# A change to a kernel

A Trainium2 kernel in Tile for eight cores. Each change is traced through the code before it is run; then its result is given, and at the end why.

## The inputs

From the reference program:

~~~python
D_MODEL = 1024
BATCH = 1
SEQ = 256
DEPTH = 2
CTX_LEN = 256
GRID_W = 64
N_MOD = 9
D_FF = 2816
NORM_EPS = 1e-6
RWKV_HEAD = 64
D_RWKV = 3 * D_MODEL // 4
RWKV_HEADS = D_RWKV // RWKV_HEAD
DECAY_RANK = 64
ICLR_RANK = 64
GATE_RANK = 128
DECAY_SCALE = 0.606531
GN_EPS = 64e-5
D_FOURIER = D_MODEL // 4
FOURIER_GROUPS = 4
FOURIER_GROUP = D_FOURIER // FOURIER_GROUPS
D_A_IN = 3 * D_RWKV + DECAY_RANK + ICLR_RANK + GATE_RANK
D_EVEN_IN = D_A_IN + D_FOURIER
D_MIX_EVEN = D_RWKV + D_FOURIER
D_CONV = 3 * D_MODEL // 4
CONV_WIDTH = 31
POOL_WIDTHS = (2, 4, 8, 16)
D_POOL = D_MODEL // 4
POOL_GROUP = D_POOL // len(POOL_WIDTHS)
D_ODD_IN = 2 * D_CONV + D_POOL
D_MIX_ODD = D_CONV + D_POOL
kernel_name = 'hybrid_rwkv7_fnet_conformer_pool_dit'
~~~

The reference program's inputs, by name, type and shape, before any split over the cores:

~~~text
x: bfloat16 [1, 256, 1024]
c: bfloat16 [1, 1024]
ctx: bfloat16 [1, 256, 1024]
c_ctx: bfloat16 [1024]
ada_w: bfloat16 [2, 1024, 9216]
ada_b: bfloat16 [2, 9216]
norm_g: bfloat16 [2, 3, 1024]
ffn1_w_gu: bfloat16 [2, 1024, 5632]
ffn1_w_down: bfloat16 [2, 2816, 1024]
ffn2_w_gu: bfloat16 [2, 1024, 5632]
ffn2_w_down: bfloat16 [2, 2816, 1024]
e_w_in: bfloat16 [1, 1024, 2816]
e_mu: bfloat16 [1, 2560]
e_w0: bfloat16 [1, 2, 768]
e_w_up: bfloat16 [1, 2, 64, 768]
e_a0: bfloat16 [1, 2, 768]
e_a_up: bfloat16 [1, 2, 64, 768]
e_g_up: bfloat16 [1, 128, 768]
e_k_k: bfloat16 [1, 768]
e_k_a: bfloat16 [1, 768]
e_r_k: bfloat16 [1, 768]
e_gn_w: bfloat16 [1, 768]
e_gn_b: bfloat16 [1, 768]
e_w_out: bfloat16 [1, 1024, 1024]
o_w_in: bfloat16 [1, 1024, 1792]
o_conv_w: bfloat16 [1, 31, 768]
o_conv_b: bfloat16 [1, 768]
o_cnorm_g: bfloat16 [1, 768]
o_pool_w: bfloat16 [1, 4, 64, 64]
o_pool_scale: bfloat16 [1, 256]
o_w_out: bfloat16 [1, 1024, 1024]
final_g: bfloat16 [1024]
~~~

## The kernel

This version passes the check below. Parts that the changes do not touch are left out, as marked.

~~~python
import numpy as np
import ml_dtypes
import concourse.bass as bass
from concourse import mybir
AX = ("core_a", "core_b", "hbm")
G8 = [list(range(8))]
BF = mybir.dt.bfloat16
F32 = mybir.dt.float32
U16 = mybir.dt.uint16
ALU = mybir.AluOpType
ACT = mybir.ActivationFunctionType
MUL, ADD, SUB, MAX = ALU.mult, ALU.add, ALU.subtract, ALU.max
def input_shard_spec():
    return {
        "x": (None, None, AX),
        "ctx": (None, None, AX),
        "norm_g": (None, None, AX),
        "final_g": (AX,),
        "ffn1_w_down": (None, AX, None),
        "ffn2_w_down": (None, AX, None),
        "o_conv_b": (None, AX),
        "o_conv_w": (None, None, AX),
# ... lines 23 to 30 left out
    def put(name, a):
        off[name] = sum(c.shape[1] for c in cols)
        cols.append(np.asarray(a, np.float32).reshape(128, -1))
# ... lines 34 to 62 left out
def _pool_table():
    out = np.zeros((4, 128, 512), np.float32)
    n = 256
    for gi, w in enumerate((2, 4, 8, 16)):
        m = np.zeros((n, n))
        for t in range(n):
            lo, hi = max(t - w // 2, 0), min(t + (w - 1 - w // 2), n - 1)
            m[lo:hi + 1, t] += 1.0 / (hi - lo + 1)
            m[t, t] -= 1.0
        out[gi] = m.reshape(2, 128, n).transpose(1, 0, 2).reshape(128, 512)
    return out.astype(ml_dtypes.bfloat16)
def _core_table():
    out = np.zeros((8, 128, 2), np.float32)
    out[:6, :, 0] = 1.0
    out[6:, :, 1] = 1.0
    return out
def kernel(tc, ins, outs):
    nc = tc.nc
    V, S, PE, GP = nc.vector, nc.scalar, nc.tensor, nc.gpsimd
# ... lines 82 to 85 left out
    with tc.tile_pool(name="sb", bufs=1) as sb, \
            tc.tile_pool(name="wk", bufs=2) as wk, \
            tc.tile_pool(name="pm", bufs=4, space=bass.MemoryType.PSUM) as pm, \
            tc.tile_pool(name="px", bufs=3, space=bass.MemoryType.PSUM) as px:
        cnt = [0]
        cur = [sb]
        GLOBAL = {"ada", "gu", "dn", "ag262", "ag132", "ag256", "a2a256", "a2a128", "snd256", "snd128", "g", "sg", "u", "act256", "act128", "rb", "dg", "sq", "bb",
                  "h0", "h1", "red", "rs", "pay262", "pay132", "hl", "gb", "xt"}
        slp = [None]
        LATE = {"gg", "bon", "b1", "bg", "gw", "fab", "sgt", "sgb", "yn", "yn2"}
        def T(shape, dt=BF, name="t"):
            cnt[0] += 1
            return cur[0].tile(shape, dt, name="%s_%d" % (name, cnt[0]))
        def W(shape, dt=BF, tag="w", bufs=2, pool=None):
            cnt[0] += 1
            if pool is not None:
                return pool.tile(shape, dt, name="%s_%d" % (tag, cnt[0]), tag=tag, bufs=bufs)
            pool = wk if tag in GLOBAL else slp[0] if tag in LATE else cur[0]
            return pool.tile(shape, dt, name="%s_%d" % (tag, cnt[0]), tag=tag, bufs=bufs)
        def MM():
            cnt[0] += 1
            return pm.tile([128, 512], F32, name="mm_%d" % cnt[0], tag="mm")
        def AU():
            cnt[0] += 1
            return px.tile([128, 512], F32, name="au_%d" % cnt[0], tag="au")
        pid = nc.sync.partition_id()
        hc = pid % 6
        last = {}
        def D(out, in_, after=None):
            i = nc.sync.dma_start(out=out, in_=in_)
            for a in ([] if after is None else [after]):
                tc.add_manual_dep(i.ins, a.ins.name,
                                  mybir.DependencyInfo(mybir.DependencyClass.Sync, mybir.DependencyReason.DATA),
                                  reason="bulk load behind an exchange")
            return i
        cst = T([128, carr.shape[1]], BF, "cst")
        def C(name, n=128):
            return cst[:, coff[name]:coff[name] + n]
# ... lines 124 to 136 left out
        def warm(n, after=None):
            ps = AU()
            for _ in range(n):
                m = PE.matmul(ps[:], lhsT=zt[:], rhs=zt[:].unsqueeze(1).to_broadcast([128, 4, 128]), start=True, stop=True)
                if after is not None:
                    tc.add_manual_dep(m.ins, after.ins.name, mybir.DependencyInfo(mybir.DependencyClass.NoSync, mybir.DependencyReason.DATA),
                                      reason="issue order")
        NV = 80
# ... lines 145 to 147 left out
        def vec(eng, name, src, n=1, p0=0, p1=128, after=None):
            vcol[name] = nv[0]
            i = eng.dma_start(out=vb[p0:p1, nv[0]:nv[0] + n], in_=src, allow_slow_non_contiguous=True)
            if after is not None:
                tc.add_manual_dep(i.ins, after.ins.name,
                                  mybir.DependencyInfo(mybir.DependencyClass.Sync, mybir.DependencyReason.DATA),
                                  reason="small load behind an exchange")
            nv[0] += n
        def col(ap):
            return ap.unsqueeze(1)
        def vv(name, i=0):
            return vf[:, vcol[name] + i:vcol[name] + i + 1]
        vcol["ab0"], vcol["ab1"], vcol["ng"] = 0, 9, 18
        nv[0] = 24
        ada = {}
        def load_ada(l, js, after=None):
            for j in js:
                ada[l, j] = W([128, 8, 128], BF, "ada", 5)
                D(ada[l, j][:], ins["ada_w"][l, :, bass.ds(j * 1024 + pid * 128, 128)].rearrange("(p k) c -> p k c", p=128), after)
# ... lines 167 to 173 left out
        def load_gu(name, l, after=None, w=None, qs=(0, 1)):
            if w is None:
                w = W([128, 8, 704], BF, "gu", 2)
            for q in qs:
                D(w[:, :, q * 352:(q + 1) * 352],
                  ins[name][l, :, bass.ds(q * 2816 + pid * 352, 352)].rearrange("(k p) c -> p k c", p=128), after)
            return w
        def load_dn(name, l, after=None):
            w = W([128, 3, 1024], BF, "dn", 2)
            D(w[:, 0:2, :], ins[name][l, 0:256, :].rearrange("(k p) c -> p k c", p=128), after)
            D(w[0:96, 2, :], ins[name][l, 256:352, :], after)
            return w
        gu0 = load_gu("ffn1_w_gu", 0)
        ow = T([128, 8, 256], BF, "ow")
# ... lines 188 to 192 left out
        mx = tc.alloc_tile_pool(name="mx", bufs=1)
        ewp = tc.alloc_tile_pool(name="ewp", bufs=1)
        ew = ewp.tile([128, 8, 768], BF, name="ew")
        wuw = mx.tile([128, 2, 128], BF, name="wuw")
        wua = mx.tile([128, 2, 128], BF, name="wua")
        gup = mx.tile([128, 128], BF, name="gup")
        ewo = mx.tile([128, 8, 128], BF, name="ewo")
        xww = mx.tile([128, 2, 256], BF, name="xww")
# ... lines 201 to 204 left out
        def load_ew(i, o, after=None):
            D(ew[:, :, 128 * i:128 * (i + 1)], ewin[:, bass.ds(o, 128)].rearrange("(k p) c -> p k c", p=128), after)
        def loads_b(after):
            D(cst[:, 256:], cdram[:, 256:], after)
            load_ada(0, (4, 3), after)
            D(ew[:, :, 384:640], ewin[:, 2304:2560].rearrange("(k p) c -> p k c", p=128), after)
            load_ew(1, hc * 128 + 768, after)
            load_ew(2, hc * 128 + 1536, after)
        def loads_vec(after):
            mu0 = ins["e_mu"][0]
            Q = nc.sync
            vec(Q, "mu_r", mu0[0:2304].rearrange("(j c) -> c j", j=3)[bass.ds(hc * 128, 128), :], 3, after=after)
            vec(Q, "mu_wg", mu0[2304:2560].rearrange("(j p) -> p j", p=128), 2, after=after)
            vec(Q, "a0", ins["e_a0"][0].rearrange("d c -> c d")[bass.ds(hc * 128, 128), :], 2, after=after)
            for nm in ("e_k_k", "e_k_a", "e_r_k", "e_gn_w", "e_gn_b"):
                vec(Q, nm, col(ins[nm][0][bass.ds(hc * 128, 128)]), after=after)
            for d in range(2):
                D(wuw[0:64, d, :], ins["e_w_up"][0, d, :, bass.ds(hc * 128, 128)], after)
                D(wuw[64:65, d, :], ins["e_w0"][0, d:d + 1, bass.ds(hc * 128, 128)], after)
                D(wua[64:128, d, :], ins["e_a_up"][0, d, :, bass.ds(hc * 128, 128)], after)
        def loads_c(after):
            load_ew(0, hc * 128, after)
            D(gup[:], ins["e_g_up"][0, :, bass.ds(hc * 128, 128)], after)
            load_ew(5, 2560 + (pid % 2) * 128, after)
            D(cm[:], mdram[bass.ds(pid, 1), :, :].rearrange("o p c -> p (o c)"), after)
            Q = nc.sync
            vec(Q, "final_g", col(ins["final_g"][:]), after=after)
            vec(Q, "cb", col(ins["o_conv_b"][0]), 1, 0, 96, after=after)
            vec(Q, "cg", col(ins["o_cnorm_g"][0]), 1, 0, 96, after=after)
            vec(Q, "ps", col(ins["o_pool_scale"][0]), 1, 96, 128, after=after)
            vec(Q, "cw", ins["o_conv_w"][0].rearrange("w c -> c w"), 31, 0, 96, after=after)
# ... lines 236 to 244 left out
        def order(inst, after):
            tc.add_manual_dep(inst.ins, after.ins.name,
                              mybir.DependencyInfo(mybir.DependencyClass.NoSync, mybir.DependencyReason.DATA),
                              reason="issue order")
        def do_mod(l, j, after=None):
            ps = AU()
            for k in range(8):
                m = PE.matmul(ps[:, 0:2], lhsT=ada[l, j][:, k, :], rhs=csil[:, k, :], start=(k == 0), stop=(k == 7))
                if after is not None:
                    order(m, after)
            V.tensor_scalar(mod[:, l, j, :], ps[:, 0:2], vv("ab%d" % l, j), None, op0=ADD)
            if j % 3 == 1:
                V.tensor_scalar(gsc[:, l, j // 3, :], mod[:, l, j, :], 1.0, vv("ng", 3 * l + j // 3), op0=ADD, op1=MUL)
            if j % 3 == 2:
                V.tensor_scalar(gate[:, l, j // 3, :], mod[:, l, j, :], 0.5 if j != 5 else 1.0, None, op0=MUL)
        ps = AU()
        PE.matmul(ps[:, 0:24], lhsT=vr[:], rhs=cst[0:24, coff["ident"]:coff["ident"] + 24], start=True, stop=True)
        V.tensor_copy(vf[:, 0:24], ps[:, 0:24])
# ... lines 263 to 265 left out
        for s in (1, 0):
            ps = AU()
            for q in range(2):
                PE.matmul(ps[:, q * 128:(q + 1) * 128], lhsT=xt[s][:, q, :], rhs=C("ident"), start=True, stop=True)
            h[s] = W([128, 256], F32, "h%d" % s, 3 - s)
            V.tensor_copy(h[s][:], ps[:, 0:256])
        NT = {0: 256, 1: 256, 2: 128, 3: 128}
        hcur = {}
        pays = {}
        def hv(s):
            return hcur[s] if s > 0 else h[0][:]
        def stats(src, dst, np_=128, eps=1024e-6 / 8):
            sq = W([128, 256], BF, "sq")
            nt = src.shape[-1]
            if np_ < 128:
                V.memset(sq[:], 0.0)
            S.activation(sq[0:np_, 0:nt], src, ACT.Square)
            ps = AU()
            nq = nt // 128
            for q in range(nq):
                PE.matmul(ps[:, q:q + 1], lhsT=sq[:, q * 128:(q + 1) * 128], rhs=C("ones", 1), start=True, stop=True)
            return V.tensor_scalar(dst, ps[:, 0:nq], eps, None, op0=ADD)
        def allgather(pay, w, stream):
            if w == 256:
                ag = W([128, 8, 262], BF, "ag262", 2)[:, :, 0:256]
            else:
                ag = W([128, 8, w], BF, "ag%d" % w, {262: 2, 132: 3, 130: 2}.get(w, 1))[:]
            with tc.collective(replica_groups=G8, shared_outs=[ag], sems=1, stream=stream) as cc:
                inc = cc.remote_dma_broadcast_einops(ag.bitcast(U16), pay[:].bitcast(U16), remote_sem=cc.sems[0], repeat="R p f -> S p R f")
                last["trig"] = cc.last_trigger
                cc.wait_inc(cc.sems[0], inc, acquire=[ag])
            return ag
        def alltoall(src, stream, nt, after=None):
            if nt == 256:
                ag = W([128, 8, 262], BF, "ag262", 2)[:, :, 0:256]
            else:
                ag = W([128, 8, nt], BF, "a2a%d" % nt, 2)[:]
            with tc.collective(replica_groups=G8, shared_outs=[ag], sems=1, stream=stream) as cc:
                inc = cc.remote_dma_broadcast_einops(ag, src[:], remote_sem=cc.sems[0], rearrange="R p S f -> S p R f")
                last["trig"] = cc.last_trigger
                if after is not None:
                    order(cc.last_trigger, after)
                cc.wait_inc(cc.sems[0], inc, acquire=[ag])
            return ag
        def norm_send(s, l, n):
            nt, ms = NT[s], int(s == 1)
            w = nt + 2 + nt // 64
            pay = W([128, w], BF, "pay%d" % w, 3)
            src = hv(s)
            V.tensor_scalar(pay[:, 0:nt], src, gsc[:, l, n, ms:ms + 1], None, op0=MUL)
            V.tensor_copy(pay[:, nt:nt + 1], mod[:, l, 3 * n, ms:ms + 1])
            V.memset(pay[:, nt + 1:nt + 2], 0.0)
            last["pay%d" % s] = stats(src, pay[:, nt + 2:w].bitcast(F32))
            return allgather(pay, w, "s%d" % s)
        def rstd_tok(st):
            nq = st.shape[-1]
            red = W([128, 2], F32, "red")
            last["red"] = V.reduce_sum(red[:, 0:nq], st.rearrange("p r t -> p t r"), axis=mybir.AxisListType.X)
            rs = W([128, 2], F32, "rs")
            GP.tensor_tensor(rs[:, 0:nq], red[:, 0:nq], nhalf[:, 0:nq], op=ALU.pow)
            return rs
        def rstd_bcast(st, nch):
            nq = st.shape[-1]
            rs = rstd_tok(st)
            hl = W([128, 2, 2], BF, "hl")
            V.tensor_scalar(hl[:, 0, 0:nq], rs[:, 0:nq], float(np.sqrt(nch)), None, op0=MUL)
            V.scalar_tensor_tensor(hl[:, 1, 0:nq], rs[:, 0:nq], float(np.sqrt(nch)), hl[:, 0, 0:nq], op0=MUL, op1=SUB)
            ps = AU()
            for q in range(nq):
                for e in range(2):
                    PE.matmul(ps[:, q * 128:(q + 1) * 128], lhsT=hl[:, e, q:q + 1].to_broadcast([128, 128]), rhs=C("ident"),
                              start=(e == 0), stop=(e == 1))
            rb = W([128, 256], F32, "rb", 3)
            S.copy(rb[:, 0:nq * 128], ps[:, 0:nq * 128])
            return rb
        MT = ((0, 128), (128, 128), (256, 96))
        def ffn(s, l, n, gu, dn, hn, bbs=None, own=True, split=False):
            nt, ms = NT[s], int(s == 1)
            ag = pays[s]
            act = W([128, 3, nt], BF, "act%d" % nt, 2)
            rb = None
            ev = []
            for i, (m0, mn) in enumerate(MT):
                pg = MM()
                pu = MM() if nt == 256 else pg
                uo = 0 if nt == 256 else 256
                nw = nt + 1 if own else nt
                for q, ps, o in ((0, pg, 0), (1, pu, uo)):
                    for k in range(8):
                        last["gu%d" % s] = PE.matmul(ps[0:mn, o:o + nw], lhsT=gu[:, k, q * 352 + m0:q * 352 + m0 + mn], rhs=ag[:, k, 0:nw],
                                                     start=(k == 0), stop=(k == 7))
                ev.append((i, mn, pg, pu, uo))
                if nt == 128 and i == 0:
                    continue
                if rb is None:
                    rb = rstd_bcast(ag[:, :, nt + 2:].bitcast(F32), 1024)
                    last["red%d" % s] = last["red"]
                for i_, mn_, pg_, pu_, uo_ in ev:
                    if own:
                        bb = W([128, 2], F32, "bb", 8)
                        bbs.append(bb)
                        V.tensor_scalar(bb[0:mn_, 0:1], pg_[0:mn_, nt:nt + 1], 1.0, None, op0=MUL)
                        V.tensor_copy(bb[0:mn_, 1:2], pu_[0:mn_, uo_ + nt:uo_ + nt + 1])
                    bb = bbs[i_]
                    g = W([128, 256], F32, "g", 2)[0:mn_, 0:nt]
                    u = W([128, 256], F32, "u", 2)[0:mn_, 0:nt]
                    sg = W([128, 256], F32, "sg", 2)[0:mn_, 0:nt]
                    V.tensor_tensor(g, pg_[0:mn_, 0:nt], rb[0:mn_, 0:nt], op=MUL)
                    V.tensor_tensor(u, pu_[0:mn_, uo_:uo_ + nt], rb[0:mn_, 0:nt], op=MUL)
                    last["silu"] = S.activation(sg, g, ACT.Silu, bias=bb[0:mn_, 0:1])
                    V.scalar_tensor_tensor(act[0:mn_, i_, :], u, bb[0:mn_, 1:2], sg, op0=ADD, op1=MUL)
                ev = []
                if split and i == 1:
                    yield
            yield
            snd = W([128, 8, nt], BF, "snd%d" % nt, 1 if nt == 256 else 2)
            per = 512 // nt
            nb = 8 // per
            def evac(m2, ps):
                dst = snd[:, m2 * per:m2 * per + per, :].rearrange("p a b -> p (a b)")
                if m2 % 2 == 0:
                    S.copy(dst, ps[:])
                else:
                    last["dve"] = last["snd%d" % s] = V.tensor_copy(dst, ps[:])
            def down(ps, m2, e, i):
                m = m2 * per + e
                m0, mn = MT[i]
                last["dn%d" % s] = PE.matmul(ps[:, e * nt:(e + 1) * nt], lhsT=dn[0:mn, i, m * 128:(m + 1) * 128], rhs=act[0:mn, i, :],
                                             start=(i == 0 and (e == 0 or nt == 256)), stop=(i == 2), skip_group_check=(nt == 128))
            if nt == 256:
                for m2 in range(nb):
                    ps = MM()
                    for e in range(per):
                        for i in range(3):
                            down(ps, m2, e, i)
                    evac(m2, ps)
                    if m2 == nb // 2 - 1:
                        yield
            else:
                pss = [MM() for _ in range(nb)]
                for i in range(2):
                    for m2 in range(nb):
                        for e in range(per):
                            down(pss[m2], m2, e, i)
                yield
                for m2 in range(nb):
                    for e in range(per):
                        down(pss[m2], m2, e, 2)
                    evac(m2, pss[m2])
            rc = alltoall(snd, "s%d" % s, nt)
            yield
            ps = AU()
            for k in range(8):
                PE.matmul(ps[:, 0:nt], lhsT=C("ident"), rhs=rc[:, k, :], start=(k == 0), stop=(k == 7))
            o = hn[:] if s < 2 else hn[:, (s - 2) * 128:(s - 1) * 128]
            V.scalar_tensor_tensor(o, ps[:, 0:nt], gate[:, l, n, ms:ms + 1], hcur[s], op0=MUL, op1=ADD)
            hcur[s] = o
            yield
        PEQ = {mybir.EngineType.PE}
        def step(g, k=1):
            for _ in range(k):
                next(g)
        def send(s, l, n):
            pays[s] = norm_send(s, l, n)
        def set_halves():
            hcur[2], hcur[3] = h[0][:, 0:128], h[0][:, 128:256]
        def ffn_chain(stages, mods=(), hook=None, fill=lambda: None):
            set_halves()
            gens = []
            hn = None
            for l, n, gu, dn in stages:
                hn = W([128, 256], F32, "h0", 3)
                bbs = []
                gens.append((ffn(2, l, n, gu, dn, hn, bbs=bbs), ffn(3, l, n, gu, dn, hn, bbs=bbs, own=False)))
            for s in (2, 3):
                send(s, *stages[0][0:2])
            warm(8)
            step(gens[0][0])
            for i, (a, b) in enumerate(gens):
                nxt = i + 1 < len(gens)
                step(a, 2)
                fill()
                step(b)
                if not nxt and hook is not None:
                    hook(last["red3"])
                step(a)
                step(b)
                if nxt:
                    send(2, *stages[i + 1][0:2])
                    fill()
                step(b)
                fill()
                for j in (mods[i] if i < len(mods) else ()):
                    do_mod(*j)
                if nxt:
                    step(gens[i + 1][0])
                step(b)
                if nxt:
                    send(3, *stages[i + 1][0:2])
                    fill()
            h[0] = hn
        def outproj(pay, w, gcol, s, l):
            ag = allgather(pay, 256, "s%d" % s)
            warm(14)
            ps = AU()
            for k in range(8):
                PE.matmul(ps[:, 0:256], lhsT=w[:, k, :], rhs=ag[:, k, :], start=(k == 0), stop=(k == 7))
            hn = W([128, 256], F32, "h%d" % s, 3 - s)
            V.scalar_tensor_tensor(hn[:], ps[:, 0:256], gcol, h[s][:], op0=MUL, op1=ADD)
            h[s] = hn
        half_ka = T([128, 4], F32, "half_ka")
        ha0 = T([128, 2], F32, "ha0")
        mus = T([128, 5, 2], F32, "mus")
        rkb = T([128, 128], BF, "rkb")
        dm = ewp.tile([128, 5, 2, 128], BF, name="dm")
        def mixer_consts():
            order(V.tensor_copy(hm[:], C("hm", 2)), last["pay1"])
            order(V.tensor_copy(vf[:, 24:36], vb[:, 24:36]), last["pay1"])
            V.tensor_scalar(half_ka[:, 0:1], vv("e_k_a"), 0.5, None, op0=MUL)
            V.tensor_scalar(half_ka[:, 1:2], vv("e_k_a"), -0.5, 1.0, op0=MUL, op1=ADD)
            V.tensor_scalar(ha0[:], vf[:, vcol["a0"]:vcol["a0"] + 2], 0.5, None, op0=MUL)
            m5 = vf[:, vcol["mu_r"]:vcol["mu_r"] + 5]
            V.tensor_scalar(mus[:, :, 0], m5, -1.0, 1.0, op0=MUL, op1=ADD)
            V.tensor_scalar(mus[:, :, 1], m5, 0.5, None, op0=MUL)
            V.tensor_scalar(rkb[:], C("blk"), vv("e_r_k"), None, op0=MUL)
            for mi in (3, 1, 2, 0, 4):
                for e in range(2):
                    S.activation(dm[:, mi, e, :], C("ident"), ACT.Copy, scale=mus[:, mi, e:e + 1])
        def proj_mm(ag, w0):
            ps = MM()
            for k in range(8):
                last["proj0"] = PE.matmul(ps[:, 0:257], lhsT=ew[:, k, w0:w0 + 128], rhs=ag[:, k, 0:257], start=(k == 0), stop=(k == 7))
            return ps
        def proj_post(ps, rb, mi, th=None):
            bb = W([128, 1], F32, "zb", 3, pool=ewp)
            V.tensor_copy(bb[:], ps[:, 256:257])
            z = T([128, 256], BF, "z")
            if mi is None:
                t0 = W([128, 256], F32, "zt", 1, pool=ewp)
                V.tensor_tensor(t0[:], ps[:, 0:256], rb[:], op=MUL)
                S.activation(z[:], t0[:], ACT.Identity, bias=bb[:])
                return z
            zp = W([128, 258], BF, "zp", 3, pool=ewp)
            V.tensor_tensor(zp[:, 1:257], ps[:, 0:256], rb[:], op=MUL)
            V.tensor_scalar(zp[:, 0:258:257], ps[:, 256:257].to_broadcast([128, 2]), -1.0, None, op0=MUL)
            p2 = AU()
            PE.matmul(p2[:, 0:256], lhsT=dm[:, mi, 0, :], rhs=zp[:, 1:257], start=True, stop=False)
            PE.matmul(p2[:, 0:256], lhsT=dm[:, mi, 1, :], rhs=zp[:, 0:256], start=False, stop=False)
            PE.matmul(p2[:, 0:256], lhsT=dm[:, mi, 1, :], rhs=zp[:, 2:258], start=False, stop=True)
            if th is not None:
                S.activation(th, p2[0:64, 0:256], ACT.Tanh, bias=bb[0:64])
            S.activation(z[:], p2[:, 0:256], ACT.Identity, bias=bb[:])
            return z
        def proj(ag, rb, w0, mi):
            return proj_post(proj_mm(ag, w0), rb, mi)
        def rsq_heads(sq, scale, lo, tag):
            ps = AU()
            for q in range(2):
                PE.matmul(ps[:, 2 * q:2 * q + 2], lhsT=sq[:, q * 128:(q + 1) * 128], rhs=C("hm", 2), start=True, stop=True)
            t = W([128, 4], F32, tag + "a", 2)
            V.tensor_scalar(t[:], ps[:, 0:4], scale, lo, op0=MUL, op1=(MAX if scale == 1.0 else ADD))
            t2 = W([128, 4], F32, tag + "b", 2)
            GP.tensor_tensor(t2[:], t[:], nhalf[:], op=ALU.pow)
            wx = W([128, 4, 64], BF, tag + "w", 2)
            V.tensor_copy(wx[:], t2[:].unsqueeze(2).to_broadcast([128, 4, 64]))
            po = AU()
            for q in range(2):
                PE.matmul(po[:, q * 128:(q + 1) * 128], lhsT=wx[:, 2 * q:2 * q + 2, :].rearrange("p h x -> p (h x)"), rhs=C("ident"), start=True, stop=True)
            return po
        def features(s, f):
            lat = s == 0
            ag = pays[s]
            pz = [proj_mm(ag, 384), proj_mm(ag, 128)]
            rb = rstd_bcast(ag[:, :, 258:262].bitcast(F32), 1024)
            yield
            wad = proj_post(pz[0], rb, 3, xww[0:64, s, :])
            k = proj_post(pz[1], rb, 1)
            yield
            pw_ = MM()
            for q in range(2):
                PE.matmul(pw_[:, q * 256:(q + 1) * 256], lhsT=xww[:, s, q * 128:(q + 1) * 128], rhs=wuw[:].rearrange("p d c -> p (d c)"), start=True, stop=True)
            thw = W([128, 2, 2, 128], BF, "thw", 1, pool=ewp)
            S.activation(thw[:].rearrange("p q d c -> p (q d c)"), pw_[:], ACT.Tanh, scale=0.5)
            yield
            pcs = MM()
            for d in range(2):
                for q in range(2):
                    o = pcs[:, d * 256 + q * 128:d * 256 + q * 128 + 128]
                    PE.matmul(o, lhsT=thw[:, q, d, :], rhs=C("mi%d" % d), start=True, stop=False)
                    PE.matmul(o, lhsT=C("ones"), rhs=C("mi%d" % d), start=False, stop=True)
            LS = -0.3032655
            we = T([128, 2, 4, 66], BF, "we")
# ... lines 558 to 566 left out
            f["wcs"] = wcs
            yield
            kkr = W([128, 256], BF, "kkr", 1, pool=ewp)
            V.tensor_scalar(kkr[:], k[:], vv("e_k_k"), None, op0=MUL)
            sq = W([128, 256], BF, "kksq", 1, pool=ewp)
            V.tensor_tensor(sq[:], kkr[:], kkr[:], op=MUL)
            prn = rsq_heads(sq, 1.0, 1e-24, "rn")
            yield
            pa_ = MM()
            for d in range(2):
                PE.matmul(pa_[:, d * 256:(d + 1) * 256], lhsT=wua[:, d, :], rhs=wad[:], start=True, stop=True)
# ... lines 578 to 592 left out
            def b2(t):
                return t[:].unsqueeze(1).to_broadcast([128, 2, 256])
# ... lines 595 to 610 left out
            def v5(a):
                return a.rearrange("p (c t) -> p c t", t=64)
# ... lines 613 to 651 left out
        def scan_group(s, d, f, X, Y, res):
            lat = s == 0
            P_ = slp[0] if lat else mx
# ... lines 655 to 664 left out
            def bc(m, n):
                return m.unsqueeze(1).to_broadcast([128, n, 128])
            def cc(name, n):
                return C(name, 64).unsqueeze(1).to_broadcast([128, n, 64])
            def unit64(out, o, lhsT, rhs):
                for c in range(2):
                    r_ = slice(c * 64, c * 64 + 64)
                    m = PE.matmul(out[r_, o:o + rhs.shape[-1]], lhsT=lhsT[r_], rhs=rhs[r_], start=True, stop=True)
                return m
# ... lines 674 to 716 left out
            for l in range(2, 7):
# ... lines 718 to 735 left out
                if l == 2 and lat:
                    for src, dst in ((qx, ff), (kx, ee)):
                        ps = MM()
                        for b in range(2):
                            sl = slice(b * 128, (b + 1) * 128)
                            PE.matmul(ps[:, b * 256:(b + 1) * 256], lhsT=src[:, d, sl], rhs=pr[:, d, 2:4, sl], start=True, stop=True)
                        V.tensor_tensor(dst[:].rearrange("p b h t -> p (b h) t"), ps[:].rearrange("p (g t) -> p g t", t=128), bc(C("mi%d" % d), 4), op=MUL)
            ps = MM()
            for u in range(4):
                last["tt%d" % s] = unit64(ps, u * 128, tt[:, u, :], pb[:, u, :])
# ... lines 746 to 749 left out
            V.tensor_scalar(he[:].rearrange("p b (h x) -> p (b h) x", h=2), p4[:, :, 64:128], -1.0, None, op0=MUL)
            yield
            phi = W([128, 4, 128], BF, "phi", 2, pool=P_)
            for b in range(2):
                pp = MM()
                PE.matmul(pp[:, 0:256], lhsT=C("ident"), rhs=bc(C("ident"), 2), start=True, stop=False)
                PE.matmul(pp[:, 0:256], lhsT=ge[:, b, :], rhs=kqe[:, b, :, 1, :], start=False, stop=True)
                S.copy(phi[:, 2 * b:2 * b + 2, :].rearrange("p c x -> p (c x)"), pp[:, 0:256])
            if lat:
                rft = W([128, 2, 128], BF, "rft", 2, pool=P_)
                ps = MM()
                for b in range(2):
                    PE.matmul(ps[:, b * 256:(b + 1) * 256], lhsT=ge[:, b, :], rhs=ff[:, b, :, :], start=True, stop=True)
# ... lines 763 to 766 left out
                for b in range(2):
                    yo = Y[:].rearrange("p (h t) -> p h t", h=2)[:, :, b * 128:(b + 1) * 128]
                    PE.matmul(yo, lhsT=ve[b][:], rhs=ee[:, b, :, :], start=False, stop=False, skip_group_check=True)
                    PE.matmul(yo, lhsT=he[:, b, :], rhs=ff[:, b, :, :], start=False, stop=False, skip_group_check=True)
            yield
            gh = last["tt%d" % s]
            X = X[d] if lat else None
            for ci in (range(4) if d == 0 else range(3, -1, -1)):
                b, c = divmod(ci, 2)
                if lat:
                    PE.matmul(Y[:].rearrange("p (h t) -> p h t", h=2)[:, :, ci * 64:(ci + 1) * 64], lhsT=X[:],
                              rhs=rft[:, b, c * 64:c * 64 + 64].unsqueeze(1).to_broadcast([128, 2, 64]),
                              start=False, stop=False, skip_group_check=True)
                    if ci == (3 if d == 0 else 0):
                        break
                ps = AU()
                order(PE.matmul(ps[:, 0:128], lhsT=kqe[:, b, c, 0, :], rhs=ve[b][:], start=True, stop=False), last.get("rec%d" % d, gh))
                PE.matmul(ps[:, 0:128], lhsT=kqe[:, b, c, 1, :], rhs=he[:, b, :], start=False, stop=(X is None))
                if X is not None:
                    last["rec%d" % d] = PE.matmul(ps[:, 0:128], lhsT=phi[:, ci, :], rhs=X[:], start=False, stop=True)
                Xn = W([128, 128], BF, "X%d" % d, 3, pool=P_)
                V.scalar_tensor_tensor(Xn[:], ps[:, 0:128], f["wcs"][:, d, ci, :], C("blk"), op0=MUL, op1=MUL)
                X = Xn
                yield
            res[d] = X
        def lockstep(gens):
            gens = list(gens)
            while gens:
                for g_ in list(gens):
                    try:
                        next(g_)
                    except StopIteration:
                        gens.remove(g_)
        def fourier(u):
            ab = W([128, 2, 256], BF, "fab", 1)
            for tt in range(2):
                ps = AU()
                PE.matmul(ps[:, 0:256], lhsT=u[:, tt * 128:(tt + 1) * 128], rhs=C("fc", 256), start=True, stop=True)
                S.copy(ab[:, tt, :], ps[:, 0:256])
            ps = AU()
            i = 0
            for tt in range(2):
                for q, nm in ((0, "ct"), (1, "st")):
                    PE.matmul(ps[:, 0:256], lhsT=ab[:, tt, q * 128:(q + 1) * 128], rhs=C("%s%d" % (nm, tt), 256), start=(i == 0), stop=(i == 3))
                    i += 1
            return ps
        w_od = {}
        def hook_ctx(after):
            pass
        def hook_lat(after):
            load_ada(0, (2,), after)
            dn0.append(load_dn("ffn1_w_down", 0, after))
            loads_b(after)
        def loads_d(after):
            D(ewo[:], ins["e_w_out"][0, :, bass.ds(pid * 128, 128)].rearrange("(k p) c -> p k c", p=128), after)
            load_ada(0, (5, 6, 7, 8), after)
            w_od["gu1"] = load_gu("ffn2_w_gu", 0, after)
            w_od["dn1"] = load_dn("ffn2_w_down", 0, after)
            w_od["gu2"] = load_gu("ffn1_w_gu", 1, after)
            w_od["dn2"] = load_dn("ffn1_w_down", 1, after)
            D(ow[:, :, 0:96],owin[:, bass.ds(pid * 96, 96)].rearrange("(k p) c -> p k c", p=128))
            D(ow[:, :, 96:192],owin[:, bass.ds(768 + pid * 96, 96)].rearrange("(k p) c -> p k c", p=128))
            D(ow[:, :, 192:256],
                             owin[:, bass.ds(1536 + (pid // 2) * 64, 64)].rearrange("(k p) c -> p k c", p=128))
            D(owo[0:96, :, :],ins["o_w_out"][0, 0:768, bass.ds(pid * 128, 128)].rearrange("(k p) c -> p k c", p=96))
            D(owo[96:128, :, :],ins["o_w_out"][0, 768:1024, bass.ds(pid * 128, 128)].rearrange("(k p) c -> p k c", p=32))
            D(pw[0:64, 96:128],ins["o_pool_w"][0, bass.ds(pid // 2, 1), :, bass.ds((pid % 2) * 32, 32)].rearrange("o c d -> (o c) d"))
            D(pbm[:],pdram[bass.ds(pid // 2, 1), :, :].rearrange("o p (a t) -> p (o a) t", a=2))
            load_ada(1, (0, 1, 2), after)
        dn0 = []
        def ffn_pair():
            hcur[1] = h[1][:]
            set_halves()
            for s in (1, 2, 3):
                send(s, 0, 0)
            hook_lat(last["pay3"])
            h1n = W([128, 256], F32, "h1", 2)
            h0n = W([128, 256], F32, "h0", 3)
            bbs = []
            c = ffn(1, 0, 0, gu0, dn0[0], h1n, bbs=[])
            a = ffn(2, 0, 0, gu0, dn0[0], h0n, bbs=bbs)
            b = ffn(3, 0, 0, gu0, dn0[0], h0n, bbs=bbs, own=False, split=True)
            step(c)
            step(a)
            for j in (2, 4, 3):
                do_mod(0, j)
            step(c, 2)
            loads_vec(last["snd1"])
            step(b)
            step(c)
            send(1, 0, 1)
            mixer_consts()
            step(b)
            order(S.activation(warmth[:], warmth[:], ACT.Exp), last["silu"])
            step(a, 2)
            step(b, 2)
            loads_c(last["snd3"])
            cur[0] = mx
            step(fc)
            step(a)
            step(b)
            step(fc)
            h[0] = h0n
            pays[0] = norm_send(0, 0, 1)
            loads_d(last["pay0"])
        f_c, f_l = {}, {}
        fc = features(1, f_c)
        with tc.manual_schedule(engines=PEQ):
            ffn_pair()
        for _ in fc:
# ... lines 877 to 888 left out
        slp[0] = tc.alloc_tile_pool(name="sl", bufs=1, reuse_waits="tile")
        Yt = px.tile([128, 512], F32, name="Yt", tag="Y", bufs=1)
        order(PE.matmul(Yt[:], lhsT=C("zero"), rhs=C("ct0", 512), start=True, stop=False, skip_group_check=True), last["proj0"])
        lsc = [scan_group(0, d, f_l, Xs, Yt, [None, None]) for d in range(2)]
        lockstep(sc + lsc)
        for j in (0, 1, 2):
            do_mod(1, j, last["tt1"])
        f_l["later"]()
        tail = tc.manual_schedule(engines=PEQ)
        tail.__enter__()
        yb = W([128, 256], BF, "yb", 1)
        S.copy(yb[0:64, :], Yt[0:64, 0:256])
        V.tensor_copy(yb[64:128, :], Yt[64:128, 256:512])
        pyc = AU()
        PE.matmul(pyc[:, 0:256], lhsT=C("cmat"), rhs=yb[:], start=True, stop=True)
        ysq = W([128, 256], BF, "ysq", 1)
# ... lines 905 to 913 left out
        tail.__exit__(None, None, None)
        slp[0].release()
        mx.release()
        od = tc.alloc_tile_pool(name="od", bufs=1, reuse_waits="tile")
        cur[0] = od
        load_ada(1, (3, 4, 5))
        dgw = T([96, 31, 96], BF, "dgw")
        taps = list(range(31))
        def filler():
            for _ in range(6):
                if taps:
                    w = taps.pop(0)
                    order(V.tensor_scalar(dgw[:, w, :], cst[0:96, coff["ident"]:coff["ident"] + 96],
                                           vf[0:96, vcol["cw"] + w:vcol["cw"] + w + 1], None, op0=MUL), last["dve"])
        w3 = {}
        def loads_3(after):
            w3["gu"] = load_gu("ffn2_w_gu", 1, after)
        with tc.manual_schedule(engines=PEQ):
            ffn_chain([(0, 2, w_od["gu1"], w_od["dn1"]), (1, 0, w_od["gu2"], w_od["dn2"])], [[], [(1, 3), (1, 4), (1, 5)]], loads_3, filler)
        oddr = tc.manual_schedule(engines=PEQ)
        oddr.__enter__()
        warm(8)
        ag = norm_send(0, 1, 1)
        warm(10)
        zps = {}
        rb = None
        for nm, c0, mn in (("gb", 96, 96), ("ga", 0, 96), ("q", 192, 64)):
            zps[nm] = ps = MM()
            for k in range(8):
                PE.matmul(ps[0:mn, 0:257], lhsT=ow[:, k, c0:c0 + mn], rhs=ag[:, k, 0:257], start=(k == 0), stop=(k == 7))
            if nm == "ga":
                rb = rstd_bcast(ag[:, :, 258:262].bitcast(F32), 1024)
                w3["dn"] = load_dn("ffn2_w_down", 1, last["red"])
                load_ada(1, (6, 7, 8), last["red"])
        warm(5)
        zz = {}
        for nm, mn in (("gb", 96), ("ga", 96), ("q", 64)):
            ps = zps[nm]
            bb = W([128, 1], F32, "ob" + nm, 1)
            V.tensor_scalar(bb[0:mn], ps[0:mn, 256:257], 0.5 if nm != "q" else 1.0, None, op0=MUL)
            t0 = W([128, 256], F32, "ot" + nm, 1)
            V.tensor_tensor(t0[0:mn], ps[0:mn, 0:256], rb[0:mn], op=MUL)
            zz[nm] = (t0, bb)
        th = W([128, 256], F32, "oth", 1)
        S.activation(th[0:96], zz["gb"][0][0:96], ACT.Tanh, scale=0.5, bias=zz["gb"][1][0:96])
        ga5 = W([128, 256], F32, "oth1", 1)
        V.tensor_scalar(ga5[0:96], zz["ga"][0][0:96], 0.5, zz["ga"][1][0:96], op0=MUL, op1=ADD)
        up = T([96, 288], BF, "up")
        GP.memset(up[:], 0.0)
        V.scalar_tensor_tensor(up[:, 15:271], th[0:96], 1.0, ga5[0:96], op0=ADD, op1=MUL)
        qt = T([128, 256], BF, "qt")
        GP.memset(qt[:], 0.0)
        S.activation(qt[0:64], zz["q"][0][0:64], ACT.Identity, bias=zz["q"][1][0:64])
        pc = MM()
        for w in range(31):
            PE.matmul(pc[0:96, 0:256], lhsT=dgw[:, w, :], rhs=up[:, w:w + 256], start=(w == 0), stop=(w == 30))
        u1 = W([128, 256], F32, "u1", 1)
        S.activation(u1[0:96], pc[0:96, 0:256], ACT.Identity, bias=vf[0:96, vcol["cb"]:vcol["cb"] + 1])
        cpay = T([128, 4], BF, "cpay")
        stats(u1[0:96], cpay[:].bitcast(F32), 96, 768e-6 / 8)
        cag = allgather(cpay, 4, "s0")
        mix1 = T([128, 256], BF, "mix1")
        qm = W([128, 2, 128], BF, "qm", 1)
        ps = AU()
        for tt in range(2):
            PE.matmul(ps[:, tt * 128:(tt + 1) * 128], lhsT=qt[:, tt * 128:(tt + 1) * 128], rhs=pw[:], start=True, stop=True)
        V.tensor_copy(qm[:].rearrange("p a b -> p (a b)"), ps[:, 0:256])
        ps = AU()
        for tt in range(2):
            PE.matmul(ps[:, 0:256], lhsT=qm[:, tt, :], rhs=pbm[:, tt, :], start=(tt == 0), stop=(tt == 1))
        V.tensor_scalar(mix1[96:128, :], ps[96:128, 0:256], vf[96:128, vcol["ps"]:vcol["ps"] + 1], None, op0=MUL)
        rb = rstd_bcast(cag.bitcast(F32), 768)
        u2 = W([128, 256], F32, "u2", 1)
        V.tensor_tensor(u2[0:96], u1[0:96], rb[0:96], op=MUL)
        S.activation(mix1[0:96, :], u2[0:96], ACT.Silu, scale=vf[0:96, vcol["cg"]:vcol["cg"] + 1])
        outproj(mix1, owo, gate[:, 1, 1, 0:1], 0, 1)
        oddr.__exit__(None, None, None)
        for j in (6, 7, 8):
            do_mod(1, j, last["gu3"])
        with tc.manual_schedule(engines=PEQ):
            ffn_chain([(1, 2, w3["gu"], w3["dn"])])
        for q in range(2):
            src = hcur[2 + q]
            fin = W([128, 128], BF, "fin", 2)
            V.tensor_scalar(fin[:], src, vv("final_g"), None, op0=MUL)
            fpay = W([128, 130], BF, "fpay", 2)
            ps = AU()
            PE.matmul(ps[:, 0:128], lhsT=fin[:], rhs=C("ident"), start=True, stop=True)
            S.copy(fpay[:, 0:128], ps[:, 0:128])
            stats(src, fpay[:, 128:130].bitcast(F32))
            fag = allgather(fpay, 130, "s%d" % (2 + q))
            rs = rstd_tok(fag[:, :, 128:130].bitcast(F32))
            ot = W([128, 8, 128], BF, "ot", 2)
            V.tensor_scalar(ot[:], fag[:, :, 0:128], rs[:, 0:1], 32.0, op0=MUL, op1=MUL)
            nc.sync.dma_start(out=outs[0][0, q * 128:(q + 1) * 128, :], in_=ot[:].rearrange("p r c -> p (r c)"))
        od.release()
~~~

## The check

Each version is built for the chip and then run in the instruction-level simulator with its race detector on. The run must end, and the outputs must be finite and agree with the reference within bounds. A version can fail by a data race, a semaphore race, a deadlock, NaN or inf, wrong values, a read of memory that it has not written, or a refusal by the build. The simulator fills memory that was never written with NaN and refuses most reads of bytes that still belong to an earlier tile. Tile gives a tile its slot at its first write; tiles of one tag take their slots in the order in which the code first writes them, while other ready work may be reordered; a deadlock over slots is found when the kernel is built.

## Change 1, to the kernel above

~~~diff
--- before.py
+++ after.py
@@ -339,14 +339,14 @@
             S.copy(rb[:, 0:nq * 128], ps[:, 0:nq * 128])
             return rb
         MT = ((0, 128), (128, 128), (256, 96))
-        def ffn(s, l, n, gu, dn, hn, bbs=None, own=True, split=False):
+        def ffn(s, l, n, gu, dn, hn, bbs=None, own=True):
             nt, ms = NT[s], int(s == 1)
             ag = pays[s]
             act = W([128, 3, nt], BF, "act%d" % nt, 2)
             rb = None
             ev = []
             for i, (m0, mn) in enumerate(MT):
-                pg = MM()
+                pg = AU() if s == 3 and i == 0 else MM()
                 pu = MM() if nt == 256 else pg
                 uo = 0 if nt == 256 else 256
                 nw = nt + 1 if own else nt
@@ -356,6 +356,7 @@
                                                      start=(k == 0), stop=(k == 7))
                 ev.append((i, mn, pg, pu, uo))
                 if nt == 128 and i == 0:
+                    yield
                     continue
                 if rb is None:
                     rb = rstd_bcast(ag[:, :, nt + 2:].bitcast(F32), 1024)
@@ -375,7 +376,7 @@
                     last["silu"] = S.activation(sg, g, ACT.Silu, bias=bb[0:mn_, 0:1])
                     V.scalar_tensor_tensor(act[0:mn_, i_, :], u, bb[0:mn_, 1:2], sg, op0=ADD, op1=MUL)
                 ev = []
-                if split and i == 1:
+                if nt == 128 and i == 1:
                     yield
             yield
             snd = W([128, 8, nt], BF, "snd%d" % nt, 1 if nt == 256 else 2)
@@ -429,44 +430,46 @@
             pays[s] = norm_send(s, l, n)
         def set_halves():
             hcur[2], hcur[3] = h[0][:, 0:128], h[0][:, 128:256]
-        def ffn_chain(stages, mods=(), hook=None, fill=lambda: None):
+        def ffn_chain(stages, post, mods=(), hook=None, fill=lambda: None, warmup=5):
             set_halves()
             gens = []
-            hn = None
             for l, n, gu, dn in stages:
                 hn = W([128, 256], F32, "h0", 3)
                 bbs = []
                 gens.append((ffn(2, l, n, gu, dn, hn, bbs=bbs), ffn(3, l, n, gu, dn, hn, bbs=bbs, own=False)))
             for s in (2, 3):
                 send(s, *stages[0][0:2])
-            warm(8)
-            step(gens[0][0])
+            warm(warmup)
             for i, (a, b) in enumerate(gens):
                 nxt = i + 1 < len(gens)
+                step(a, 3)
+                step(b, 2)
+                if not nxt and hook is not None:
+                    hook(last["red3"])
                 step(a, 2)
                 fill()
                 step(b)
-                if not nxt and hook is not None:
-                    hook(last["red3"])
+                step(b)
                 step(a)
-                step(b)
                 if nxt:
                     send(2, *stages[i + 1][0:2])
-                    fill()
+                else:
+                    post(2)
+                fill()
                 step(b)
                 fill()
                 for j in (mods[i] if i < len(mods) else ()):
                     do_mod(*j)
-                if nxt:
-                    step(gens[i + 1][0])
                 step(b)
                 if nxt:
                     send(3, *stages[i + 1][0:2])
-                    fill()
+                else:
+                    post(3)
+                fill()
             h[0] = hn
         def outproj(pay, w, gcol, s, l):
             ag = allgather(pay, 256, "s%d" % s)
-            warm(14)
+            warm(6)
             ps = AU()
             for k in range(8):
                 PE.matmul(ps[:, 0:256], lhsT=w[:, k, :], rhs=ag[:, k, :], start=(k == 0), stop=(k == 7))
@@ -845,14 +848,14 @@
             bbs = []
             c = ffn(1, 0, 0, gu0, dn0[0], h1n, bbs=[])
             a = ffn(2, 0, 0, gu0, dn0[0], h0n, bbs=bbs)
-            b = ffn(3, 0, 0, gu0, dn0[0], h0n, bbs=bbs, own=False, split=True)
+            b = ffn(3, 0, 0, gu0, dn0[0], h0n, bbs=bbs, own=False)
             step(c)
-            step(a)
+            step(a, 3)
             for j in (2, 4, 3):
                 do_mod(0, j)
             step(c, 2)
             loads_vec(last["snd1"])
-            step(b)
+            step(b, 2)
             step(c)
             send(1, 0, 1)
             mixer_consts()
@@ -929,31 +932,34 @@
         def loads_3(after):
             w3["gu"] = load_gu("ffn2_w_gu", 1, after)
         with tc.manual_schedule(engines=PEQ):
-            ffn_chain([(0, 2, w_od["gu1"], w_od["dn1"]), (1, 0, w_od["gu2"], w_od["dn2"])], [[], [(1, 3), (1, 4), (1, 5)]], loads_3, filler)
+            ffn_chain([(0, 2, w_od["gu1"], w_od["dn1"]), (1, 0, w_od["gu2"], w_od["dn2"])], lambda s: send(s, 1, 1), [[(1, 3), (1, 4), (1, 5)]], loads_3, filler)
         oddr = tc.manual_schedule(engines=PEQ)
         oddr.__enter__()
-        warm(8)
-        ag = norm_send(0, 1, 1)
-        warm(10)
-        zps = {}
-        rb = None
-        for nm, c0, mn in (("gb", 96, 96), ("ga", 0, 96), ("q", 192, 64)):
-            zps[nm] = ps = MM()
-            for k in range(8):
-                PE.matmul(ps[0:mn, 0:257], lhsT=ow[:, k, c0:c0 + mn], rhs=ag[:, k, 0:257], start=(k == 0), stop=(k == 7))
-            if nm == "ga":
-                rb = rstd_bcast(ag[:, :, 258:262].bitcast(F32), 1024)
-                w3["dn"] = load_dn("ffn2_w_down", 1, last["red"])
-                load_ada(1, (6, 7, 8), last["red"])
-        warm(5)
         zz = {}
         for nm, mn in (("gb", 96), ("ga", 96), ("q", 64)):
-            ps = zps[nm]
-            bb = W([128, 1], F32, "ob" + nm, 1)
-            V.tensor_scalar(bb[0:mn], ps[0:mn, 256:257], 0.5 if nm != "q" else 1.0, None, op0=MUL)
-            t0 = W([128, 256], F32, "ot" + nm, 1)
-            V.tensor_tensor(t0[0:mn], ps[0:mn, 0:256], rb[0:mn], op=MUL)
-            zz[nm] = (t0, bb)
+            zz[nm] = (MM(), W([128, 256], F32, "ot" + nm, 1), W([128, 1], F32, "ob" + nm, 1))
+        OD = (("gb", 96, 96), ("ga", 0, 96), ("q", 192, 64))
+        for hf in range(2):
+            ag = pays[2 + hf]
+            o = hf * 256
+            nw = 129 if hf == 0 else 128
+            for nm, c0, mn in OD:
+                for k in range(8):
+                    PE.matmul(zz[nm][0][0:mn, o:o + nw], lhsT=ow[:, k, c0:c0 + mn], rhs=ag[:, k, 0:nw], start=(k == 0), stop=(k == 7))
+                if nm == "ga":
+                    rb = rstd_bcast(ag[:, :, 130:132].bitcast(F32), 1024)
+                    if hf == 1:
+                        w3["dn"] = load_dn("ffn2_w_down", 1, last["red"])
+                        load_ada(1, (6, 7, 8), last["red"])
+            for nm, c0, mn in OD:
+                ps, t0, bb = zz[nm]
+                if hf == 0:
+                    V.tensor_scalar(bb[0:mn], ps[0:mn, 128:129], 0.5 if nm != "q" else 1.0, None, op0=MUL)
+                V.tensor_tensor(t0[0:mn, hf * 128:hf * 128 + 128], ps[0:mn, o:o + 128], rb[0:mn, 0:128], op=MUL)
+            if hf == 0:
+                warm(6)
+        warm(5)
+        zz = {nm: v[1:] for nm, v in zz.items()}
         th = W([128, 256], F32, "oth", 1)
         S.activation(th[0:96], zz["gb"][0][0:96], ACT.Tanh, scale=0.5, bias=zz["gb"][1][0:96])
         ga5 = W([128, 256], F32, "oth1", 1)
@@ -990,10 +996,9 @@
         oddr.__exit__(None, None, None)
         for j in (6, 7, 8):
             do_mod(1, j, last["gu3"])
-        with tc.manual_schedule(engines=PEQ):
-            ffn_chain([(1, 2, w3["gu"], w3["dn"])])
-        for q in range(2):
-            src = hcur[2 + q]
+        def final(s):
+            q = s - 2
+            src = hcur[s]
             fin = W([128, 128], BF, "fin", 2)
             V.tensor_scalar(fin[:], src, vv("final_g"), None, op0=MUL)
             fpay = W([128, 130], BF, "fpay", 2)
@@ -1001,9 +1006,11 @@
             PE.matmul(ps[:, 0:128], lhsT=fin[:], rhs=C("ident"), start=True, stop=True)
             S.copy(fpay[:, 0:128], ps[:, 0:128])
             stats(src, fpay[:, 128:130].bitcast(F32))
-            fag = allgather(fpay, 130, "s%d" % (2 + q))
+            fag = allgather(fpay, 130, "s%d" % s)
             rs = rstd_tok(fag[:, :, 128:130].bitcast(F32))
             ot = W([128, 8, 128], BF, "ot", 2)
             V.tensor_scalar(ot[:], fag[:, :, 0:128], rs[:, 0:1], 32.0, op0=MUL, op1=MUL)
             nc.sync.dma_start(out=outs[0][0, q * 128:(q + 1) * 128, :], in_=ot[:].rearrange("p r c -> p (r c)"))
+        with tc.manual_schedule(engines=PEQ):
+            ffn_chain([(1, 2, w3["gu"], w3["dn"])], final)
         od.release()
~~~

### Trace

1. Hunks in order.
 - `ffn` loses `split`. `pg` for `s == 3 and i == 0` moves from tag `mm` to tag `au`. A `yield` is added at i=0, and the i=1 yield now applies to every nt=128 call.
 - `ffn_chain` gains `post` and `warmup`; its steps, hook, mods and fills move.
 - `warm` in `outproj` goes from 14 to 6.
 - `ffn_pair` gets new step counts.
 - The odd-layer call passes `lambda s: send(s, 1, 1)` as `post`, with mods now in trip 0.
 - The odd projection runs in two token halves from `pays[2]`, `pays[3]` (tag `ag132`), into PSUM columns 0 and 256 of three `mm` tiles.
 - The final loop becomes `final(s)`, called as `post`.

2. Yield counts. With nt=128: Y1 after i=0, Y2 after i=1, Y3 after the loop, Y4 after the `range(2)` downs, Y5 after `alltoall`, Y6 after the residual. With nt=256: four yields, as before, since the new ones need `nt == 128`.
 - `ffn_pair`: `step(a, 3)` gives Y3, then `step(a, 2)` Y5, then `step(a)` Y6. For b: `step(b, 2)` Y2, `step(b)` Y3, `step(b, 2)` Y5, `step(b)` Y6. c takes 1+2+1 = 4.
 - `ffn_chain`: a takes 3+2+1 = 6; b takes 2+1+1+1+1 = 6. No generator is stepped past its end or left short.

3. Does b read a `bbs` entry before a appends it? b's i=0 and i=1 evacuations run in its second step, after `step(a, 3)` has appended all three. Tag `bb` has 8 slots and each stage takes 3, so stage 0's are spent before reuse. `pays[s]` is read at the first `next`. For stage 1, `send(2, ...)` and `send(3, ...)` both stand before `step(a, 3)`. Closed.

4. PSUM slots. Tag `mm` has 4 banks, `au` 3, `Y` 1: eight in all.
 - One trip's `mm` order: A0, A1, A2, B1, Ad0, Ad1, B2, Bd0, Bd1 (nb = 8/4 = 2). A0 and A1 are drained after a's `rstd_bcast`, while only two are held. B1 finds a bank once A0 is drained. While `step(a)` waits for its exchange, only Bd0 and Bd1 remain open.
 - `au`: b's i=0 bank stays held until `rb` exists, and `rstd_bcast` needs one more, which makes two of three. `step(b, 2)` is continuous, so no other `au` tile comes between. Earlier `au` readers do not depend on later PE work, so the PE order forced by `manual_schedule` makes no cycle.

5. The i=0 `au` bank receives gate columns 0:128 and up columns 256:384. The second `start=True` clears the bank's written bits but not its data, as the Trainium skill's PSUM page states, and the first group has already stopped. Both are read complete.

6. Hook and weights. `hook(last["red3"])` follows `step(b, 2)`. b's i=1 body has then set `last["red%d" % s]`, so the value belongs to the current stage. `load_gu` has two slots: gu0, gu1, gu2, then w3 over gu1. gu1 is read only in stage 0, while b's remaining i=2 reads gu2. `w3["dn"]` likewise takes dn1's slot, after stage 0.

7. Are the modulations ready when `post(2)` runs? It needs `mod[:, 1, 3]` and `gsc[:, 1, 1]`, made by j=3 and j=4. Under the old mods position (trip 1, after the sends) they would be late, but the list is now `[[(1, 3), (1, 4), (1, 5)]]`, so they run in trip 0. Their `ada` loads are issued before the chain. They wait only on five rotating slots whose earlier users, (1,0) to (1,2), were multiplied before the tail. j=5 supplies `gate[:, 1, 1, 0:1]` for `outproj`. Closed.

8. Taps: 31, popped 6 per fill. There are four fills in each trip, eight in all; the sixth pops the last one. `dgw` is full before `pc`, and `last["dve"]` was set by earlier evacuations.

9. Exchanges. `ag132` has 3 slots: stage 0 takes t1 and t2, stage 1 t3 and t4 (over t1), odd t5 (over t2) and t6 (over t3), and the last chain t7 (over t4). Each overwritten one has its last reader earlier in the PE order: t3 is read by a of stage 1, done before `post(3)`. Each core emits the same sequence on `s2` and `s3`: a's alltoall, its gather, b's alltoall, its gather. Each gather has its own `tc.collective` and its wait with `acquire=[ag]`. No wait is dropped along with the removed `norm_send(0, 1, 1)`.

10. Odd half 0: `nw = 129` reads payload columns 0:129, all written (128 values plus the modulation column). `bb` reads PSUM column 128, which this half alone writes. Half 1 writes columns 256:384 and reads payload 0:128. `ag[:, :, 130:132].bitcast(F32)` starts at byte 260 with a 264-byte row, both multiples of 4, and yields nq=1; `rb[:, 0:128]` is written and only that part is read.

11. Can half 1's matmul collide in the bank with half 0's vector reads? They share a tile, and tracking by bank within a tile orders PE after the vector reads. Those reads need `rb` of half 0, whose matmuls precede half 1 on PE, so that wait ends. Half 1's `start=True` clears bits only; half 0 has been read and is never accumulated again. Three `mm` tiles are held, and `pc` is a fourth.

12. Both halves of `t0` are written before `th`, `ga5` and `qt`. After `v[1:]`, index 0 is `t0` and index 1 is `bb`, which matches the later uses. Each `tensor_tensor` has one PSUM and one SBUF operand, which is legal.

13. `hn = None` is gone, but the stages loop always binds `hn`, and `h[0] = hn` closes the chain with both halves written. `outproj` and `set_halves` then read the right tile. Tag `h0` keeps 3 slots.

14. `final(2)` runs after a's Y6, where `hcur[2]` is the finished half; `final(3)` after b's Y6. `fin`, `fpay`, `ag130` and `ot` have two slots for two calls, in the same pool as before. Output rows use `q = s - 2`, so 0:128 and 128:256. The vector reduction of `final(2)` waits on a gather whose senders all precede it on every core, so b's remaining work cannot be needed by it.

15. Weighing: the partly omitted `ffn` and `features` lines do not decide any of this. The riskiest new access is the half-1 matmul into a bank whose half 0 is still being read; tracking by bank within the tile closes it, and the earlier `rstd_bcast` keeps it from hanging. No fault was found, so a pass is forecast.

Verdict before the run: it passes the check (chance of passing: 86 in 100).

### Result

The version passed the check.

## Why change 1 passed

A near version read memory that it had not written, or went out of bounds:

~~~text
concourse.bass_interp.WorkerFailure: Worker process crashed during simulation: 1 (exit code 1), 2 (exit code 1), 3 (exit code 1), 4 (exit code 1), 5 (exit code 1), 6 (exit code 1), 7 (exit code 1), 8 (exit code 1)
Worker 1 raised RuntimeError: Attempt to read data for sbuf tensor mod_21_163 (id: 32) accessed memory that's uninitialized
(The other workers' errors are in this exception's `raised`, and on stderr.)
~~~

From that version to this one:

~~~diff
--- before.py
+++ after.py
@@ -933,5 +933,5 @@
             w3["gu"] = load_gu("ffn2_w_gu", 1, after)
         with tc.manual_schedule(engines=PEQ):
-            ffn_chain([(0, 2, w_od["gu1"], w_od["dn1"]), (1, 0, w_od["gu2"], w_od["dn2"])], lambda s: send(s, 1, 1), [[], [(1, 3), (1, 4), (1, 5)]], loads_3, filler)
+            ffn_chain([(0, 2, w_od["gu1"], w_od["dn1"]), (1, 0, w_od["gu2"], w_od["dn2"])], lambda s: send(s, 1, 1), [[(1, 3), (1, 4), (1, 5)]], loads_3, filler)
         oddr = tc.manual_schedule(engines=PEQ)
         oddr.__enter__()
~~~

The weakest place was the timing of the layer-1 modulation. `post(2)` is now called inside the last trip of `ffn_chain`, and `send(s, 1, 1)` reads `gsc[:, l, n, ms:ms + 1]` and `mod[:, l, 3 * n, ms:ms + 1]` with l=1, n=1. `do_mod(1, 3)` and `do_mod(1, 4)` are the calls that write those values. The mods loop runs after `post(2)` in the same trip, so the work has to be listed for trip 0. The line that keeps it right passes `[[(1, 3), (1, 4), (1, 5)]]`.

The near version passes `[[], [(1, 3), (1, 4), (1, 5)]]`, which puts those calls in trip 1, after `post(2)`. Its message names `mod_21_163` as uninitialized. Tile takes dependencies from the code order, so a read coded before its only write gets no wait. The `gsc` read was unwritten too. The `mod` copy likely came first because it waits on no new residual.

In the kernel before the change the same list was safe, because `norm_send(0, 1, 1)` stood after the whole chain. The rule comes from the code and the message.

The other risk, half 1's matmuls into a bank still being read, is closed by Tile's same-bank serialization within a tensor.

On a chip. No chip run of this version is shown, and a pass in the simulator leaves that open.

The trace in hindsight. The forecast was right. Step 7 decided it, naming the hazard that the near version's message shows.

Two statements in step 7 are false. "(trip 1, after the sends)": the mods stand after `post(2)` but before `post(3)`, so only the first send would be early. "earlier users, (1,0) to (1,2)": the printed load order is (0,7), (0,8), (1,0) to (1,2), (1,3) to (1,5). Five rotating slots give (1,3), (1,4), (1,5) the places of (0,7), (0,8), (1,0). That slot argument therefore rests on the calls for (0,7) and (0,8), which are not in the printed lines.

Three smaller slips change no conclusion. Step 4 has B1 find a bank "once A0 is drained", but A0, A1, A2 and B1 are four tiles for four `mm` banks, so Ad0 is the first tile of the trip that needs A0's bank. Step 9 gives the last chain only t7, but that chain sends on both streams, so it also takes t8 (over t5), whose last reader, odd half 0, stands earlier. Step 15 calls the `ffn` lines partly omitted, but `ffn` is printed whole; of the two it names, only `features` has lines left out.

The pass settles that these slots free in time, and steps 4, 9 and 11 on PSUM slots, `ag132` reuse and the shared bank, for the checker only.

To carry over. When a send is moved into a loop trip, find the call that writes each scale or shift it reads, and check by trip and by position within the trip that this call stands before the send in code order.
